# A change to a kernel

A Trainium2 kernel in Tile for eight cores. Each change is traced through the code before it is run; then its result is given, and at the end why.

## The inputs

From the reference program:

~~~python
D_MODEL = 1024
BATCH = 1
SEQ = 256
DEPTH = 2
D_MIX = D_MODEL
GLA_WIDTH = D_MODEL // 4
N_GLA_HEADS = 4
GLA_DV = GLA_WIDTH // N_GLA_HEADS
GLA_DK = GLA_DV // 2
GLA_Q = N_GLA_HEADS * GLA_DK
GLA_V = N_GLA_HEADS * GLA_DV
GLA_RANK = 16
GATE_TEMP = 16.0
GLA_CHUNK = 64
DIFF_WIDTH = D_MODEL // 2
DIFF_DQK = 64
N_DIFF_HEADS = DIFF_WIDTH // (2 * DIFF_DQK)
DIFF_DV = 2 * DIFF_DQK
DIFF_QK = N_DIFF_HEADS * 2 * DIFF_DQK
DIFF_V = N_DIFF_HEADS * DIFF_DV
Q_BLOCK = 128
NUM_BUCKETS = 32
MAX_DISTANCE = 128
CONV_CH = D_MODEL // 4
CONV_K = 31
D_FF = 2816
PLE_DIM = 256
NORM_EPS = 1e-6
IN_SPLIT_SIZES = (GLA_Q, GLA_Q, GLA_V, GLA_V, GLA_RANK, GLA_RANK,
                  DIFF_QK, DIFF_QK, DIFF_V, CONV_CH, CONV_CH)
D_IN = GLA_Q * 2 + GLA_V * 2 + GLA_RANK * 2 + DIFF_QK * 2 + DIFF_V + CONV_CH * 2
kernel_name = "hybrid_gla_diffattn_conformer_encoder"
~~~

The reference program's inputs, by name, type and shape, before any split over the cores:

~~~text
x: bfloat16 [1, 256, 1024]
p: bfloat16 [2, 1, 256, 256]
ffn1_norm: bfloat16 [2, 1024]
ffn1_w_gate: bfloat16 [2, 1024, 2816]
ffn1_w_up: bfloat16 [2, 1024, 2816]
ffn1_w_down: bfloat16 [2, 2816, 1024]
mix_norm: bfloat16 [2, 1024]
w_in: bfloat16 [2, 1024, 2848]
w_out: bfloat16 [2, 1024, 1024]
gla_gk_up_f: bfloat16 [2, 16, 128]
gla_gk_bias_f: bfloat16 [2, 128]
gla_gk_up_b: bfloat16 [2, 16, 128]
gla_gk_bias_b: bfloat16 [2, 128]
gla_out_norm: bfloat16 [2, 64]
diff_q_norm: bfloat16 [2, 64]
diff_k_norm: bfloat16 [2, 64]
diff_lambda: bfloat16 [2, 4, 64]
diff_out_norm: bfloat16 [2, 128]
rel_bias: bfloat16 [32, 4, 2]
conv_dw_w: bfloat16 [2, 31, 256]
conv_dw_b: bfloat16 [2, 256]
conv_norm_g: bfloat16 [2, 256]
conv_norm_b: bfloat16 [2, 256]
ffn2_norm: bfloat16 [2, 1024]
ffn2_w_gate: bfloat16 [2, 1024, 2816]
ffn2_w_up: bfloat16 [2, 1024, 2816]
ffn2_w_down: bfloat16 [2, 2816, 1024]
ple_norm: bfloat16 [2, 1024]
ple_w_gate: bfloat16 [2, 1024, 1024]
ple_w_proj: bfloat16 [2, 256, 1024]
~~~

## The kernel

This version passes the check below.

~~~python
import math
import numpy as np
import ml_dtypes
import concourse.bass as bass
from concourse import mybir
BF = mybir.dt.bfloat16
F32 = mybir.dt.float32
A = mybir.AluOpType
F = mybir.ActivationFunctionType
AX = mybir.AxisListType
MESH = ("core_a", "core_b", "hbm")
HEAD = ("core_a", "core_b")
G8 = [list(range(8))]
EPS = 1e-6
def input_shard_spec():
    return {
        "x": (None, MESH, None),
        "p": (None, None, MESH, None),
        "ffn1_w_gate": (None, None, MESH),
        "ffn1_w_up": (None, None, MESH),
        "ffn1_w_down": (None, MESH, None),
        "ffn2_w_gate": (None, None, MESH),
        "ffn2_w_up": (None, None, MESH),
        "ffn2_w_down": (None, MESH, None),
        "gla_gk_up_f": (None, None, HEAD),
        "gla_gk_up_b": (None, None, HEAD),
        "gla_gk_bias_f": (None, HEAD),
        "gla_gk_bias_b": (None, HEAD),
        "rel_bias": (None, HEAD, None),
    }
def _bucket(rel):
    n = np.abs(rel)
    q = np.log(np.maximum(n, 1).astype(np.float32) / np.float32(8)) / np.float32(math.log(16.0))
    large = 8 + (q.astype(np.float32) * np.float32(8)).astype(np.int32)
    large = np.minimum(large, 15)
    return (rel > 0).astype(np.int32) * 16 + np.where(n < 8, n, large)
def _bf(a):
    return np.ascontiguousarray(np.asarray(a, np.float32).astype(ml_dtypes.bfloat16))
def _constants():
    eye = np.eye(128)
    blk = np.kron(np.eye(2), np.ones((64, 64))) / 64
    rep = np.zeros((128, 128))
    for r in range(32):
        rep[r, r::32] = 1
    mats = np.concatenate(
        [eye, np.full((128, 128), 1 / 1024), np.full((128, 128), 1 / 128), blk, np.full((128, 128), 1 / 256), rep,
         eye - 1 / 256, np.full((128, 128), -1 / 256)], 1)
    oneh = np.zeros((32, 512))
    for i in range(511):
        oneh[_bucket(np.array(255 - i)), i] = 1
    tok = np.arange(256)
    own = np.zeros((128, 256))
    dirs = np.zeros((4, 128, 1024 + 16))
    for m in range(4):
        g = slice(32 * m, 32 * m + 32)
        inside = (tok // 64 == m)
        own[g] = inside
        after, before = tok // 64 > m, tok // 64 < m
        dirs[0, g, 0:256], dirs[0, g, 256:512] = after, inside
        dirs[1, g, 0:256], dirs[1, g, 256:512] = inside, before
    for pr in range(2):
        j = 128 * pr + np.arange(128)
        dirs[0, :, 512 + 256 * pr:768 + 256 * pr] = tok[None, :] >= j[:, None]
        dirs[1, :, 512 + 256 * pr:768 + 256 * pr] = tok[None, :] <= j[:, None]
    for d, sg in ((0, 1.0), (1, -1.0)):
        dirs[d, :, 1024] = sg
        dirs[d, :, 1025] = (np.arange(128) % 32) // 16 == d
        dirs[d, d, 1026] = 1
        dirs[d + 2] = dirs[d]
        dirs[d, :, 1027] = 1
        dirs[d + 2, :, 1028] = 1
    return _bf(mats), _bf(oneh), _bf(own), _bf(dirs)
def kernel(tc, ins, outs):
    nc = tc.nc
    pid = nc.partition_id()
    head = pid // 2
    par = pid % 2
    c_mats, c_oneh, c_own, c_dirs = _constants()
    d_mats = nc.inline_tensor(c_mats, name="c_mats")
    d_oneh = nc.inline_tensor(c_oneh, name="c_oneh")
    d_own = nc.inline_tensor(c_own, name="c_own")
    d_dirs = nc.inline_tensor(c_dirs, name="c_dirs")
    d_bias = nc.dram_tensor("bias_scr", [2, 512], BF, kind="Internal")
    import contextlib
    with contextlib.ExitStack() as st:
        cp = st.enter_context(tc.sbuf_pool(name="cp", bufs=1))
        wf = st.enter_context(tc.sbuf_pool(name="wf", bufs=2))
        wm = st.enter_context(tc.sbuf_pool(name="wm", bufs=1))
        ap = st.enter_context(tc.sbuf_pool(name="ap", bufs=2))
        mp = st.enter_context(tc.sbuf_pool(name="mp", bufs=1))
        xp = st.enter_context(tc.sbuf_pool(name="xp", bufs=2))
        pw = st.enter_context(tc.psum_pool(name="pw", bufs=7))
        pj = st.enter_context(tc.psum_pool(name="pj", bufs=1))
        st.enter_context(tc.manual_schedule())
        _body(tc, nc, ins, outs, pid, head, par, cp, wf, wm, ap, mp, xp, pw, pj, d_mats, d_oneh, d_own, d_dirs, d_bias)
def _body(tc, nc, ins, outs, pid, head, par, cp, wf, wm, ap, mp, xp, pw, pj, d_mats, d_oneh, d_own, d_dirs, d_bias):
    V, S, T, P = nc.vector, nc.scalar, nc.tensor, nc.gpsimd
    mm = T.matmul
    def psum(name):
        return pw.tile([128, 512], F32, name=name, tag="ps")
    def raw(i):
        return i.ins if hasattr(i, "ins") else i
    def after(dma, inst):
        if inst is not None:
            tc.add_manual_dep(raw(dma), raw(inst).name,
                              mybir.DependencyInfo(mybir.DependencyClass.Sync, mybir.DependencyReason.DATA), reason="load slot")
    S.preload_act_table_set("natural_log_exp_and_others")
    mats = cp.tile([128, 1024], BF, name="mats")
    xin = cp.tile([32, 1024], BF, name="xin")
    grow = cp.tile([64, 128], BF, name="grow")
    gains = cp.tile([128, 4, 2, 8], BF, name="gains")
    nc.sync.dma_start(out=xin[:], in_=ins["x"][0, :, :])
    S.dma_start(out=mats[:, 0:256], in_=d_mats[:, 0:256])
    for i, k in enumerate(("ffn1_norm", "mix_norm", "ffn2_norm", "ple_norm")):
        (nc.sync, S)[i % 2].dma_start(out=grow[16 * i:16 * i + 16, :], in_=ins[k].rearrange("l (b p) -> (l b) p", b=8))
    S.dma_start(out=mats[:, 256:1024], in_=d_mats[:, 256:1024])
    ident, o1024, o128, blk64, o256, rep, cen, ncen = (mats[:, 128 * i:128 * i + 128] for i in range(8))
    eps = cp.tile([128, 1], F32, name="eps")
    V.memset(eps[:], EPS)
    weights = {}
    def stage_ffn(l, which):
        wg = wf.tile([128, 8, 352], BF, name="wg", tag="wg")
        wu = wf.tile([128, 8, 352], BF, name="wu", tag="wu")
        wd = wf.tile([128, 3, 1024], BF, name="wd", tag="wd")
        weights[which, l] = (wg, wu, wd)
        def gu(t, k):
            src = ins[f"{which}_w_{k}"][l].rearrange("(b p) f -> p b f", b=8)
            return lambda g, eng=nc.sync: after(eng.dma_start(out=t[:], in_=src), g)
        def down(g):
            src = ins[f"{which}_w_down"][l]
            after(nc.sync.dma_start(out=wd[:, 0:2, :], in_=src[0:256, :].rearrange("(t p) f -> p t f", p=128)), g)
            after(nc.sync.dma_start(out=wd[0:96, 2, :], in_=src[256:352, :]), g)
        return dict(g=gu(wg, "gate"), u=gu(wu, "up"), d=down)
    def stage_mix(l):
        w = ins["w_in"][l].rearrange("(b p) f -> p b f", b=8)
        wo = ins["w_out"][l]
        t = dict(
            gq=wm.tile([128, 8, 32], BF, name="w_gq"), gk=wm.tile([128, 8, 32], BF, name="w_gk"),
            low=wm.tile([128, 8, 32], BF, name="w_low"), go=wm.tile([128, 8, 256], BF, name="w_go"),
            dq=wm.tile([128, 8, 128], BF, name="w_dq"), dk=wm.tile([128, 8, 128], BF, name="w_dk"),
            v=wm.tile([128, 8, 192], BF, name="w_v"), cv=wm.tile([128, 8, 512], BF, name="w_cv"),
            od=wm.tile([128, 4, 1024], BF, name="w_od"), og=wm.tile([128, 2, 1024], BF, name="w_og"),
            oc=wm.tile([128, 2, 1024], BF, name="w_oc"), gqr=wm.tile([128, 8, 4, 32], BF, name="w_gqr"))
        weights["mix", l] = t
        def ld(dst, src):
            return lambda g: after(nc.sync.dma_start(out=dst, in_=src), g)
        return dict(
            go=ld(t["go"][:], w[:, :, 512:768]),
            low=ld(t["low"][:], w[:, :, 768:800]),
            gq=ld(t["gq"][:], w[:, :, bass.ds(head * 32, 32)]),
            gk=ld(t["gk"][:], w[:, :, bass.ds(head * 32 + 128, 32)]),
            dk=ld(t["dk"][:], w[:, :, bass.ds(head * 128 + 1312, 128)]),
            dq=ld(t["dq"][:], w[:, :, bass.ds(head * 128 + 800, 128)]),
            v0=ld(t["v"][:, :, 0:64], w[:, :, bass.ds(head * 64 + 256, 64)]),
            v1=ld(t["v"][:, :, 64:192], w[:, :, bass.ds(head * 128 + 1824, 128)]),
            ca=ld(t["cv"][:, :, 0:256], w[:, :, 2336:2592]),
            cg=ld(t["cv"][:, :, 256:512], w[:, :, 2592:2848]),
            oc=ld(t["oc"][:], wo[768:1024, :].rearrange("(t p) f -> p t f", p=128)),
            od=ld(t["od"][:], wo[256:768, :].rearrange("(t p) f -> p t f", p=128)),
            og=ld(t["og"][:], wo[0:256, :].rearrange("(t p) f -> p t f", p=128)))
    def stage_ple(l):
        g = wm.tile([128, 8, 1024], BF, name="w_pg", tag="w_pg")
        q = wm.tile([128, 2, 1024], BF, name="w_pp")
        weights["ple", l] = (g, q)
        src = ins["ple_w_gate"][l].rearrange("(b p) f -> p b f", b=8)
        def piece(i):
            return lambda s: after(nc.sync.dma_start(out=g[:, 2 * i:2 * i + 2, :], in_=src[:, 2 * i:2 * i + 2, :]), s)
        out = {f"g{i}": piece(i) for i in range(4)}
        out["q"] = lambda s: after(nc.sync.dma_start(out=q[:], in_=ins["ple_w_proj"][l].rearrange("(b p) f -> p b f", b=2)), s)
        return out
    def run(st, keys, g=None):
        for k in keys.split():
            st[k](g)
    f1 = [None, None]
    f2 = [None, None]
    mx = [None, None]
    pl = [None, None]
    f1[0] = stage_ffn(0, "ffn1")
    run(f1[0], "g")
    cw = cp.tile([68, 256], BF, name="cw")
    nrows = cp.tile([8, 128], BF, name="nrows")
    dirs = cp.tile([128, 1040], BF, name="dirs")
    own = cp.tile([128, 256], BF, name="own")
    oneh = cp.tile([32, 512], BF, name="oneh")
    relb = cp.tile([32, 2], BF, name="relb")
    upr = cp.tile([32, 2, 32], BF, name="upr")
    brow = cp.tile([2, 2, 32], BF, name="brow")
    lamt = cp.tile([128, 2, 4, 64], BF, name="lamt")
    pin = cp.tile([32, 2, 256], BF, name="pin")
    tab = cp.tile([2, 512], BF, name="tab")
    d = nc.sync.dma_start
    V.memset(nrows[:], 0.0)
    d(out=cw[0:62, :], in_=ins["conv_dw_w"].rearrange("l k c -> (l k) c"))
    for i, k in enumerate(("conv_dw_b", "conv_norm_g", "conv_norm_b")):
        d(out=cw[62 + 2 * i:64 + 2 * i, :], in_=ins[k][:, :])
    d(out=oneh[:], in_=d_oneh[:, :])
    d(out=relb[:], in_=ins["rel_bias"][:, 0, :])
    d(out=upr[0:16, :, :], in_=ins["gla_gk_up_f"].rearrange("l r d -> r l d"))
    d(out=upr[16:32, :, :], in_=ins["gla_gk_up_b"].rearrange("l r d -> r l d"))
    d(out=brow[0:1, :, :], in_=ins["gla_gk_bias_f"][:, :].unsqueeze(0))
    d(out=brow[1:2, :, :], in_=ins["gla_gk_bias_b"][:, :].unsqueeze(0))
    for i, k in enumerate(("diff_q_norm", "diff_k_norm")):
        for m in range(2):
            d(out=nrows[2 * i:2 * i + 2, 64 * m:64 * m + 64], in_=ins[k][:, :])
    for m in range(2):
        d(out=nrows[4:6, 64 * m:64 * m + 64], in_=ins["gla_out_norm"][:, :])
    d(out=nrows[6:8, :], in_=ins["diff_out_norm"][:, :])
    d(out=dirs[:], in_=d_dirs[bass.ds(pid % 4, 1), :, :].rearrange("o p f -> (o p) f"))
    d(out=own[:], in_=d_own[:, :])
    class Group:
        def __init__(self, outs):
            self.cm = tc.collective(replica_groups=G8, shared_outs=outs, sems=len(outs))
            self.cc = self.cm.__enter__()
            self.i = 0
        def close(self):
            self.cm.__exit__(None, None, None)
        def send(self, dst, src, **kw):
            sem = self.cc.sems[self.i]
            self.i += 1
            inc = self.cc.remote_dma_broadcast_einops(dst, src, remote_sem=sem, **kw)
            self.cc.wait_inc(sem, inc, acquire=[dst])
        def gather(self, dst, src):
            self.send(dst, src, repeat="R p f -> S p R f")
        def alltoall(self, dst, src):
            self.send(dst, src, rearrange="R p S f -> S p R f")
    scratch = pj.tile([128, 512], F32, name="scratch")
    junk = cp.tile([128, 512], BF, name="junk")
    V.memset(junk[:], 0.5)
    def warm(n):
        for _ in range(n):
            mm(scratch[:], junk[:, 0:128], junk[:], start=True, stop=True)
    def rstd_of(ss_ps, n, name, parts=128):
        ln = ap.tile([128, n], F32, name=name + "_ln")
        rs = ap.tile([128, n], F32, name=name + "_rs")
        S.activation(ln[0:parts, :], ss_ps, F.Ln, bias=eps[0:parts, :])
        S.activation(rs[0:parts, :], ln[0:parts, :], F.Exp, scale=-0.5)
        return rs
    def norm_parts(x, gi, l, xg):
        sq = ap.tile([128, 8, 16], BF, name="n_sq")
        S.activation(sq[:], x[:], F.Square)
        V.tensor_tensor(out=xg[:], in0=x[:], in1=gains[:, gi, l, :].unsqueeze(2).to_broadcast([128, 8, 16]), op=A.mult)
        ps = psum("n_ps")
        for b in range(8):
            mm(ps[:, 0:16], o1024, sq[:, b, :], start=b == 0, stop=b == 7)
        return rstd_of(ps[:, 0:16], 16, "n")
    def norm(x, gi, l, h_out):
        xg = ap.tile([128, 8, 16], F32, name="n_xg")
        rs = norm_parts(x, gi, l, xg)
        return V.tensor_tensor(out=h_out, in0=xg[:], in1=rs[:].unsqueeze(1).to_broadcast([128, 8, 16]), op=A.mult)
    def sigmoid_of(gc, shape, name):
        e = mp.tile(shape, F32, name=name + "_e")
        s = mp.tile(shape, F32, name=name + "_s")
        S.activation(e[:], gc, F.Exp, scale=-1.0)
        S.activation(e[:], e[:], F.Ln, bias=1.0)
        S.activation(s[:], e[:], F.Exp, scale=-1.0)
        return s
    hT = cp.tile([128, 10, 8, 32], BF, name="hT")
    V.memset(hT[:, 0, :, :], 0.0)
    V.memset(hT[:, 9, :, :], 0.0)
    hS = hT[:, 1:9, :, :]
    nothing = lambda *a: None
    class Ffn:
        def __init__(self, l, which, gi):
            self.l, self.gi = l, gi
            self.wg, self.wu, self.wd = weights[which, l]
            self.hF = [xp.tile([128, 8, 8, 16], BF, name=f"hF{s}") for s in range(2)]
            self.r = [xp.tile([128, 8, 128], BF, name=f"r{s}") for s in range(2)]
            self.acts = [[], []]
        def bufs(self):
            return [self.hF[0][:], self.hF[1][:], self.r[0][:], self.r[1][:]]
        def N(self, s, x, cc):
            h = ap.tile([128, 8, 16], BF, name=f"h{s}")
            norm(x, self.gi, self.l, h[:])
            cc.gather(self.hF[s][:].rearrange("p r b t -> p r (b t)"), h[:].rearrange("p b t -> p (b t)"))
        def G(self, s, tiles=(0, 1, 2), on_start=nothing, on_tile=nothing):
            for t in tiles:
                n = 128 if t < 2 else 96
                pg, pu = psum("f_pg"), psum("f_pu")
                for j, w in enumerate((self.wg, self.wu)):
                    for b in range(8):
                        i = mm((pg, pu)[j][0:n, 0:128], w[:, b, 128 * t:128 * t + n], self.hF[s][:, :, b, :], start=b == 0, stop=b == 7)
                        if t == 0 and j == 0 and b == 0:
                            on_start(i)
                gc = ap.tile([128, 128], F32, name="f_gc")
                V.tensor_scalar(out=gc[0:n, :], in0=pg[0:n, 0:128], scalar1=-43.0, scalar2=None, op0=A.max)
                e = ap.tile([128, 128], F32, name="f_e")
                S.activation(e[0:n, :], gc[0:n, :], F.Exp, scale=-1.0)
                S.activation(e[0:n, :], e[0:n, :], F.Ln, bias=1.0)
                S.activation(e[0:n, :], e[0:n, :], F.Exp, scale=-1.0)
                gu = ap.tile([128, 128], F32, name="f_gu")
                V.tensor_tensor(out=gu[0:n, :], in0=gc[0:n, :], in1=pu[0:n, 0:128], op=A.mult)
                on_tile(t)
                a = ap.tile([128, 128], BF, name=f"f_a{t}")
                V.tensor_tensor(out=a[0:n, :], in0=gu[0:n, :], in1=e[0:n, :], op=A.mult)
                self.acts[s].append((a, n))
        def D(self, s, cc):
            y = xp.tile([128, 8, 8, 16], BF, name=f"y{s}")
            dn = [psum("f_pd") for _ in range(2)]
            for t, (a, n) in enumerate(self.acts[s]):
                for b in range(8):
                    mm(dn[b // 4][:, 128 * (b % 4):128 * (b % 4) + 128], self.wd[0:n, t, 128 * b:128 * b + 128], a[0:n, :],
                       start=t == 0 and b % 4 == 0, stop=t == 2, skip_group_check=True)
                    if t == 2 and b % 4 == 3:
                        dst = y[:, :, b - 3:b + 1, :].rearrange("p s b t -> p b s t")
                        src = dn[b // 4][:].rearrange("p (b s t) -> p b s t", b=4, s=8)
                        if b == 7:
                            S.copy(out=dst, in_=src)
                        else:
                            V.tensor_copy(out=dst, in_=src)
            cc.alltoall(self.r[s][:], y[:].rearrange("p s b t -> p s (b t)"))
        def U(self, s, x, on_sum=nothing):
            ps = psum("f_sum")
            for k in range(8):
                i = mm(ps[:, 0:128], ident, self.r[s][:, k, :], start=k == 0, stop=k == 7)
                if k == 0:
                    on_sum(i)
            xn = ap.tile([128, 8, 16], F32, name=f"x{s}")
            V.scalar_tensor_tensor(out=xn[:].rearrange("p b t -> p (b t)"), in0=ps[:, 0:128], scalar=0.5,
                                   in1=x[:].rearrange("p b t -> p (b t)"), op0=A.mult, op1=A.add)
            return xn
    ones2 = cp.tile([2, 256], BF, name="ones2")
    KZ = cp.tile([128, 4, 64], BF, name="KZ")
    ysend = cp.tile([128, 8, 48], BF, name="ysend")
    V.memset(ones2[:], 1.0)
    V.memset(KZ[:], 0.0)
    V.memset(ysend[:], 0.0)
    warm(5)
    xh = [ap.tile([128, 8, 16], F32, name=f"x{s}") for s in range(2)]
    xps = pw.tile([128, 8, 32], BF, name="xps", tag="ps")
    for b in range(8):
        T.transpose(xps[:, b, :], xin[:, 128 * b:128 * b + 128], ident[0:32, 0:32])
    for s in range(2):
        V.tensor_copy(out=xh[s][:], in_=xps[:, :, 16 * s:16 * s + 16])
    gps = pw.tile([128, 64], BF, name="gps", tag="ps")
    T.transpose(gps[:], grow[:], ident[0:64, 0:64])
    V.tensor_copy(out=gains[:].rearrange("p i l b -> p (i l b)"), in_=gps[:])
    cwT = cp.tile([128, 2, 68], BF, name="cwT")
    cpar = cp.tile([128, 2, 6], F32, name="cpar")
    sg = cp.tile([128, 5], F32, name="sg")
    pT = cp.tile([128, 2, 2, 32], BF, name="pT")
    up = cp.tile([128, 2, 4, 32], BF, name="up")
    bias2 = cp.tile([2, 2, 4, 32], BF, name="bias2")
    bias = cp.tile([128, 2, 256], BF, name="bias")
    nlam = cp.tile([128, 2], F32, name="nlam")
    nT = cp.tile([128, 8], F32, name="nT")
    def setup_taps():
        ps = pw.tile([128, 2, 68], BF, name="cwps", tag="ps")
        for k in range(2):
            T.transpose(ps[:, k, :], cw[:, 128 * k:128 * k + 128], ident[0:68, 0:68])
        V.tensor_copy(out=cwT[:], in_=ps[:])
        V.tensor_copy(out=cpar[:], in_=ps[:, :, 62:68])
    def setup_bias():
        ps = psum("bps")
        mm(ps[0:2, 0:512], relb[:], oneh[:], start=True, stop=True)
        V.tensor_copy(out=tab[:], in_=ps[0:2, 0:512])
        d(out=d_bias[:, :], in_=tab[:])
    def setup_bias_read():
        for r in range(8):
            d(
                out=bias[16 * r:16 * r + 16, :, :],
                in_=bass.AP(tensor=d_bias[:, :].tensor, offset=32 * r, ap=[[1, 16], [512, 2], [1, 256 + 16]])[:, :, bass.ds(par * 16, 256)])
    def setup_rest():
        V.tensor_copy(out=sg[:], in_=dirs[:, 1024:1029])
        ps = pw.tile([128, 8], BF, name="nps", tag="ps")
        T.transpose(ps[:], nrows[:], ident[0:8, 0:8])
        V.tensor_copy(out=nT[:], in_=ps[:])
        V.tensor_scalar(out=nT[:, 0:2], in0=nT[:, 0:2], scalar1=0.125, scalar2=None, op0=A.mult)
        for l in range(2):
            li = 0.8 - 0.6 * math.exp(-0.3 * l)
            V.tensor_scalar(out=nT[:, 6 + l:7 + l], in0=nT[:, 6 + l:7 + l], scalar1=1.0 - li, scalar2=None, op0=A.mult)
        ups = psum("ups")
        mm(ups[:, 0:64], rep[0:32, :], upr[:].rearrange("r l d -> r (l d)"), start=True, stop=True)
        for l in range(2):
            V.tensor_scalar(out=up[:, l, :, :], in0=ups[:, 32 * l:32 * l + 32].unsqueeze(1).to_broadcast([128, 4, 32]),
                            scalar1=sg[:, 1:2], scalar2=None, op0=A.mult)
            V.tensor_scalar(out=bias2[:, l, :, :], in0=brow[:, l, :].unsqueeze(1).to_broadcast([2, 4, 32]),
                            scalar1=sg[0:2, 2:3], scalar2=None, op0=A.mult)
    def setup_pT():
        pps = pw.tile([128, 2, 2, 32], BF, name="pps", tag="ps")
        for l in range(2):
            for kb in range(2):
                T.transpose(pps[:, l, kb, :], pin[:, l, 128 * kb:128 * kb + 128], ident[0:32, 0:32])
        V.tensor_copy(out=pT[:], in_=pps[:])
    def setup_lambda():
        lpr = cp.tile([128, 4, 64], F32, name="lpr")
        lsm = cp.tile([128, 4], F32, name="lsm")
        lv = lamt[:].rearrange("p l (a b) d -> p (l a) b d", b=2)
        V.tensor_tensor(out=lpr[:], in0=lv[:, :, 0, :], in1=lv[:, :, 1, :], op=A.mult)
        V.tensor_reduce(out=lsm[:], in_=lpr[:], axis=AX.X, op=A.add)
        S.activation(lsm[:], lsm[:], F.Exp)
        for l in range(2):
            li = 0.8 - 0.6 * math.exp(-0.3 * l)
            V.scalar_tensor_tensor(out=nlam[:, l:l + 1], in0=lsm[:, 2 * l + 1:2 * l + 2], scalar=-li, in1=lsm[:, 2 * l:2 * l + 1],
                                   op0=A.add, op1=A.subtract)
    class Diag:
        def __init__(self, l):
            self.l = l
            self.todo = [(k, t) for k in range(2) for t in range(0, 31, 2)]
            self.dg = wm.tile([128, 2, 31, 128], BF, name="diag")
        def build(self, n, eng=None):
            for _ in range(n):
                if self.todo:
                    k, t = self.todo.pop(0 if eng is None else -1)
                    m = min(2, 31 - t)
                    (eng or V).tensor_tensor(
                        out=self.dg[:, k, t:t + m, :], in0=ident.unsqueeze(1).to_broadcast([128, m, 128]),
                        in1=cwT[:, k, 31 * self.l + t:31 * self.l + t + m].unsqueeze(2).to_broadcast([128, m, 128]), op=A.mult)
    diag = [None, None]
    def mixer_norm(x, l, s, h):
        norm(x, 1, l, h[:, :, 16 * s:16 * s + 16])
    def mixer(x, h, l, on_wait=nothing, on_start=nothing, on_sent=nothing):
        w = weights["mix", l]
        dg = diag[l].dg
        yr = mp.tile([128, 8, 48], BF, name="yr")
        cc = Group([hS, yr[:]])
        cc.gather(hS.rearrange("p r b t -> p r (b t)"), h[:].rearrange("p b t -> p (b t)"))
        sc = [psum(f"m_s{m}") for m in range(2)]
        for m in range(2):
            mm(sc[m][:, 0:256], ident, bias[:, m, ::-1], start=True, stop=False)
        zps = psum("m_z")
        z = zps[:, 0:256]
        mm(z, bias2[:, l, :, :].rearrange("p m d -> p (m d)"), ones2[:], start=True, stop=False)
        warm(6)
        on_wait()
        lps = psum("m_low")
        for i in range(2):
            for j in range(4):
                b = 2 * j + i
                ins0 = mm(lps[32 * j:32 * j + 32, 0:256], w["low"][:, b, :], hS[:, :, b, :], start=i == 0, stop=i == 1,
                          tile_position=(0, 32 * j))
                if i == 0 and j == 0:
                    on_start(ins0)
        lowT = mp.tile([128, 256], BF, name="lowT")
        S.copy(out=lowT[:], in_=lps[:, 0:256])
        dps = psum("m_qk")
        for b in range(8):
            mm(dps[:, 256:384], w["dq"][:, b, :], hS[:, :, b, bass.ds(par * 16, 16)], start=b == 0, stop=b == 7)
        mm(z, up[:, l, :, :].rearrange("p m d -> p (m d)"), lowT[:], start=False, stop=True)
        for b in range(8):
            mm(dps[:, 0:256], w["dk"][:, b, :], hS[:, :, b, :], start=b == 0, stop=b == 7)
        az = mp.tile([128, 256], F32, name="az")
        S.activation(az[:], z, F.Abs)
        S.activation(az[:], az[:], F.Exp, scale=-1.0)
        S.activation(az[:], az[:], F.Ln, bias=1.0)
        sq = mp.tile([128, 384], BF, name="m_sq")
        S.activation(sq[:], dps[:, 0:384], F.Square)
        gl = mp.tile([128, 256], F32, name="gl")
        V.scalar_tensor_tensor(out=gl[:], in0=z, scalar=0.0, in1=az[:], op0=A.min, op1=A.subtract)
        gO = mp.tile([128, 256], F32, name="gO")
        P.tensor_tensor(out=gO[:], in0=gl[:], in1=own[:], op=A.mult)
        cps = [psum("m_cg"), psum("m_ca")]
        def conv_in(i):
            for b in range(8):
                mm(cps[1 - i // 2][:, 96 * (i % 2):96 * (i % 2) + 96], w["cv"][:, b, 128 * i:128 * i + 128], hT[:, bass.ds(pid, 3), b, :],
                   start=b == 0, stop=b == 7)
        conv_in(2)
        conv_in(3)
        sps = psum("m_ss")
        mm(sps[:, 0:384], blk64, sq[:], start=True, stop=True)
        conv_in(0)
        conv_in(1)
        cg = mp.tile([128, 192], F32, name="cg")
        V.tensor_scalar(out=cg[:], in0=cps[0][:, 0:192], scalar1=-43.0, scalar2=None, op0=A.max)
        rs = rstd_of(sps[:, 0:384], 384, "m")
        cs = sigmoid_of(cg[:], [128, 192], "c")
        LF = mp.tile([128, 256], F32, name="LF")
        LR = mp.tile([128, 256], F32, name="LR")
        V.tensor_tensor_scan(out=LF[:], data0=gl[:], data1=dirs[:, 0:256], initial=0.0, op0=A.add, op1=A.mult)
        V.tensor_tensor_scan(out=LR[:, ::-1], data0=gl[:, ::-1], data1=dirs[:, 256:512][:, ::-1], initial=0.0,
                             op0=A.add, op1=A.mult)
        V.tensor_tensor(out=LF[:], in0=LF[:], in1=LR[:], op=A.subtract)
        kn = mp.tile([128, 256], BF, name="kn")
        qn = mp.tile([128, 128], BF, name="qn")
        V.scalar_tensor_tensor(out=qn[:], in0=dps[:, 256:384], scalar=nT[:, l:l + 1], in1=rs[:, 256:384], op0=A.mult, op1=A.mult)
        V.scalar_tensor_tensor(out=kn[:], in0=dps[:, 0:256], scalar=nT[:, 2 + l:3 + l], in1=rs[:, 0:256], op0=A.mult, op1=A.mult)
        E = mp.tile([128, 256], F32, name="E")
        V.scalar_tensor_tensor(out=E[:], in0=LF[:], scalar=sg[:, 0:1], in1=gO[:], op0=A.mult, op1=A.add)
        qps = psum("m_q")
        for b in range(8):
            mm(qps[:, 0:256], w["gqr"][:, b, :, :].rearrange("p m d -> p (m d)"), hS[:, :, b, :], start=b == 0, stop=b == 7)
        for b in range(8):
            for m in range(4):
                mm(qps[32 * m:32 * m + 32, 256:320], w["gk"][:, b, :], hS[:, 2 * m:2 * m + 2, b, :], start=b == 0, stop=b == 7,
                   tile_position=(0, 32 * m))
        vps = psum("m_v")
        def values(k):
            for b in range(8):
                for j in range(4):
                    mm(vps[32 * j:32 * j + 32, 192 * k:192 * k + 192], hS[:, 4 * k + j, b, :], w["v"][:, b, :],
                       start=b == 0, stop=b == 7, tile_position=(0, 32 * j))
        values(0)
        for m in range(2):
            g = slice(64 * m, 64 * m + 64)
            mm(sc[m][:, 0:256], qn[g, :], kn[g, :], start=False, stop=True)
        u = mp.tile([128, 2, 96], BF, name="u")
        V.tensor_tensor(out=u[:].rearrange("p k t -> p (k t)"), in0=cps[1][:, 0:192], in1=cs[:], op=A.mult)
        kps = psum("m_k")
        def conv_taps(k):
            for t in range(31):
                mm(kps[:, 32 * k:32 * k + 32], dg[:, k, t, :], u[:, k, 17 + t:49 + t], start=t == 0, stop=t == 30)
        values(1)
        EQ = mp.tile([128, 256], F32, name="EQ")
        WK = mp.tile([128, 64], F32, name="WK")
        S.activation(EQ[:], E[:], F.Exp, scale=1.0 / 16)
        for m in range(4):
            g = slice(32 * m, 32 * m + 32)
            S.activation(WK[g, :], E[g, 64 * m:64 * m + 64], F.Exp, scale=-1.0 / 16)
        pr = mp.tile([128, 2, 256], BF, name="pr")
        nmx = mp.tile([128, 2], F32, name="nmx")
        den = mp.tile([128, 2], F32, name="den")
        for m in range(2):
            V.tensor_reduce(out=nmx[:, m:m + 1], in_=sc[m][:, 0:256], axis=AX.X, op=A.max, negate=True)
            S.activation(pr[:, m, :], sc[m][:, 0:256], F.Exp, bias=nmx[:, m:m + 1], accum_out=den[:, m:m + 1])
        vsb = mp.tile([128, 2, 192], BF, name="vsb")
        S.copy(out=vsb[:], in_=vps[:, 0:384].rearrange("p (k f) -> p k f", k=2))
        Q = mp.tile([128, 256], BF, name="Q")
        V.tensor_tensor(out=Q[:], in0=qps[:, 0:256], in1=EQ[:], op=A.mult)
        for m in range(4):
            g = slice(32 * m, 32 * m + 32)
            V.scalar_tensor_tensor(out=KZ[g, m, :], in0=qps[g, 256:320], scalar=32.0 ** -0.5, in1=WK[g, :],
                                   op0=A.mult, op1=A.mult)
        aps = [psum("m_A0"), psum("m_A1")]
        for k in range(2):
            mm(aps[k][:, 0:256], KZ[:, 2 * k:2 * k + 2, :].rearrange("p m c -> p (m c)"), Q[:], start=True, stop=True)
        V.reciprocal(den[:], den[:])
        dsm = mp.tile([128, 2, 128], BF, name="dsm")
        V.tensor_scalar(out=dsm[:, 0, :], in0=ident, scalar1=den[:, 0:1], scalar2=None, op0=A.mult)
        V.tensor_scalar(out=dsm[:, 1, :], in0=ident, scalar1=den[:, 1:2], scalar2=nlam[:, l:l + 1], op0=A.mult, op1=A.mult)
        tps = psum("m_t")
        for k in range(2):
            for m in range(2):
                mm(tps[:, 128 * k:128 * k + 128], pr[:, m, 128 * k:128 * k + 128], dsm[:, m, :], start=m == 0, stop=m == 1)
        ops = psum("m_o")
        At = mp.tile([128, 2, 256], BF, name="At")
        for k in range(2):
            V.tensor_tensor(out=At[:, k, :], in0=aps[k][:, 0:256], in1=dirs[:, 512 + 256 * k:768 + 256 * k], op=A.mult)
            mm(ops[0:64, 0:256], vsb[:, k, 0:64], At[:, k, :], start=k == 0, stop=k == 1)
        wT = mp.tile([128, 256], BF, name="wT")
        S.copy(out=wT[:], in_=tps[:, 0:256])
        ods = psum("m_od")
        for k in range(2):
            mm(ods[:, 0:128], vsb[:, k, 64:192], wT[:, 128 * k:128 * k + 128], start=k == 0, stop=k == 1)
        V.tensor_scalar(out=ysend[64:128, :, 16:48], in0=ops[0:64, 0:256].rearrange("p (s t) -> p s t", s=8),
                        scalar1=sg[0:64, 4:5], scalar2=None, op0=A.mult)
        S.activation(ysend[0:64, :, 16:48], ops[0:64, 0:256].rearrange("p (s t) -> p s t", s=8), F.Copy, scale=sg[0:64, 3:4])
        i = V.tensor_copy(out=ysend[:, :, 0:16], in_=ods[:, 0:128].rearrange("p (s t) -> p s t", s=8))
        on_sent(i)
        conv_taps(0)
        conv_taps(1)
        c = mp.tile([128, 2, 32], BF, name="c")
        lnps = psum("m_ln")
        xq = mp.tile([128, 64], BF, name="xq")
        cc.alltoall(yr[:], ysend[:])
        cc.close()
        for k in range(2):
            V.tensor_scalar(out=c[:, k, :], in0=kps[:, 32 * k:32 * k + 32], scalar1=cpar[:, k, l:l + 1], scalar2=None, op0=A.add)
        for k in range(2):
            for k2 in range(2):
                mm(lnps[:, 32 * k:32 * k + 32], cen if k == k2 else ncen, c[:, k2, :], start=k2 == 0, stop=k2 == 1)
        S.activation(xq[:], lnps[:, 0:64], F.Square)
        for k in range(2):
            mm(lnps[:, 64:96], o256, xq[:, 32 * k:32 * k + 32], start=k == 0, stop=k == 1)
        crs = rstd_of(lnps[:, 64:96], 32, "c")
        gops = psum("m_go")
        for e in range(2):
            for b in range(8):
                mm(gops[:, 32 * e:32 * e + 32], w["go"][:, b, 128 * e:128 * e + 128], h[:, b, :], start=b == 0, stop=b == 7)
        warm(3)
        yc0 = mp.tile([128, 2, 32], F32, name="yc0")
        for k in range(2):
            V.scalar_tensor_tensor(out=yc0[:, k, :], in0=lnps[:, 32 * k:32 * k + 32], scalar=cpar[:, k, 2 + l:3 + l], in1=crs[:], op0=A.mult, op1=A.mult)
        for k in range(2):
            V.tensor_scalar(out=yc0[:, k, :], in0=yc0[:, k, :], scalar1=cpar[:, k, 4 + l:5 + l], scalar2=-43.0, op0=A.add, op1=A.max)
        goc = mp.tile([128, 64], F32, name="goc")
        V.tensor_scalar(out=goc[:], in0=gops[:, 0:64], scalar1=-43.0, scalar2=None, op0=A.max)
        e1 = mp.tile([128, 2, 32], F32, name="y_e")
        ys = mp.tile([128, 2, 32], F32, name="y_s")
        e2 = mp.tile([128, 64], F32, name="go_e")
        gos = mp.tile([128, 64], F32, name="go_s")
        S.activation(e1[:], yc0[:], F.Exp, scale=-1.0)
        S.activation(e2[:], goc[:], F.Exp, scale=-1.0)
        S.activation(e1[:], e1[:], F.Ln, bias=1.0)
        S.activation(e2[:], e2[:], F.Ln, bias=1.0)
        S.activation(ys[:], e1[:], F.Exp, scale=-1.0)
        S.activation(gos[:], e2[:], F.Exp, scale=-1.0)
        odq = mp.tile([128, 8, 16], BF, name="odq")
        V.tensor_tensor(out=odq[:], in0=yr[:, :, 0:16], in1=yr[:, :, 0:16], op=A.mult)
        og = mp.tile([128, 2, 32], F32, name="og")
        V.tensor_reduce(out=og[:], in_=yr[:, :, 16:48].rearrange("p (j s) t -> p j t s", s=4), axis=AX.X, op=A.add)
        ogq = mp.tile([128, 2, 32], BF, name="ogq")
        V.tensor_tensor(out=ogq[:], in0=og[:], in1=og[:], op=A.mult)
        yc = mp.tile([128, 2, 32], BF, name="yc")
        V.tensor_tensor(out=yc[:], in0=yc0[:], in1=ys[:], op=A.mult)
        V.scalar_tensor_tensor(out=gos[:], in0=goc[:], scalar=nT[:, 4 + l:5 + l], in1=gos[:], op0=A.mult, op1=A.mult)
        fps = psum("m_f")
        mm(fps[:, 0:128], o128, odq[:].rearrange("p r t -> p (r t)"), start=True, stop=True)
        mm(fps[:, 128:192], blk64, ogq[:].rearrange("p j t -> p (j t)"), start=True, stop=True)
        dr = rstd_of(fps[:, 0:192], 192, "d")
        wps = psum("m_w")
        for b in range(8):
            for k in range(2):
                mm(wps[:, 32 * b:32 * b + 32], w["oc"][:, k, 128 * b:128 * b + 128], yc[:, k, :], start=b == 0 and k == 0, stop=False,
                   skip_group_check=True)
        warm(2)
        V.tensor_tensor(out=og[:].rearrange("p j t -> p (j t)"), in0=og[:].rearrange("p j t -> p (j t)"), in1=gos[:], op=A.mult)
        yd = mp.tile([128, 4, 32], BF, name="yd")
        V.scalar_tensor_tensor(out=yd[:].rearrange("p e (d t) -> p (e d) t", d=2), in0=yr[:, :, 0:16], scalar=nT[:, 6 + l:7 + l],
                               in1=dr[:, 0:128].rearrange("p (r t) -> p r t", t=16), op0=A.mult, op1=A.mult)
        yg = mp.tile([128, 2, 32], BF, name="yg")
        V.tensor_tensor(out=yg[:].rearrange("p j t -> p (j t)"), in0=og[:].rearrange("p j t -> p (j t)"), in1=dr[:, 128:192], op=A.mult)
        for b in range(8):
            for e in range(4):
                mm(wps[:, 32 * b:32 * b + 32], w["od"][:, e, 128 * b:128 * b + 128], yd[:, e, :], start=False, stop=False, skip_group_check=True)
        for b in range(8):
            for e in range(2):
                mm(wps[:, 32 * b:32 * b + 32], w["og"][:, e, 128 * b:128 * b + 128], yg[:, e, :], start=False, stop=e == 1, skip_group_check=True)
        xn = []
        for s in range(2):
            xn.append(ap.tile([128, 8, 16], F32, name=f"x{s}"))
            V.tensor_tensor(out=xn[s][:], in0=wps[:, 0:256].rearrange("p (b t) -> p b t", b=8)[:, :, 16 * s:16 * s + 16], in1=x[s][:], op=A.add)
        return xn
    def ple_proj(l):
        wp = weights["ple", l][1]
        pps = psum("p_p")
        for b in range(8):
            for k in range(2):
                mm(pps[:, 32 * b:32 * b + 32], wp[:, k, 128 * b:128 * b + 128], pT[:, l, k, :], start=k == 0, stop=k == 1)
        pv = mp.tile([128, 8, 32], F32, name="pv")
        S.copy(out=pv[:], in_=pps[:, 0:256].rearrange("p (b t) -> p b t", b=8))
        return pv
    class Ple:
        def __init__(self, l, s, x, pv):
            self.l, self.s, self.x, self.pv = l, s, x, pv
            self.xg = ap.tile([128, 8, 16], BF, name="p_xg")
            self.rs = norm_parts(x, 3, l, self.xg)
            self.ps = psum("p_g")
        def gate(self, bs, on_start=nothing):
            wg = weights["ple", self.l][0]
            for b in bs:
                for k in range(8):
                    i = mm(self.ps[:, 16 * b:16 * b + 16], wg[:, k, 128 * b:128 * b + 128], self.xg[:, k, :], start=k == 0, stop=k == 7)
                    if b == 0 and k == 0:
                        on_start(i)
        def finish(self, out=None):
            gc = ap.tile([128, 8, 16], F32, name="p_gc")
            V.tensor_tensor(out=gc[:], in0=self.ps[:, 0:128].rearrange("p (b t) -> p b t", b=8),
                            in1=self.rs[:].unsqueeze(1).to_broadcast([128, 8, 16]), op=A.mult)
            V.tensor_scalar(out=gc[:], in0=gc[:], scalar1=-43.0, scalar2=None, op0=A.max)
            g = sigmoid_of(gc[:], [128, 8, 16], "p")
            V.tensor_tensor(out=g[:], in0=g[:], in1=self.pv[:, :, 16 * self.s:16 * self.s + 16], op=A.mult)
            if out is None:
                xn = ap.tile([128, 8, 16], F32, name=f"x{self.s}")
                out = xn[:]
            else:
                xn = None
            V.tensor_tensor(out=out, in0=self.x[:], in1=g[:], op=A.add)
            return xn
    def replicate_gq(l):
        w = weights["mix", l]
        P.tensor_copy(out=w["gqr"][:], in_=w["gq"][:].unsqueeze(2).to_broadcast([128, 8, 4, 32]))
    def first_ffn(l, ff, cc, x, sent, tile_a, tile_b, start_a):
        ff.G(0, on_start=start_a, on_tile=tile_a)
        ff.D(0, cc)
        ff.G(1, on_start=lambda i: run(mx[l], "gq gk cg ca", i), on_tile=tile_b)
        ff.D(1, cc)
        cc.close()
        sent()
        h = ap.tile([128, 8, 32], BF, name="h_mix")
        xn = [None, None]
        xn[0] = ff.U(0, x[0])
        mixer_norm(xn[0], l, 0, h)
        warm(4)
        xn[1] = ff.U(1, x[1])
        mixer_norm(xn[1], l, 1, h)
        return xn, h
    diag[0] = Diag(0)
    mx[0] = stage_mix(0)
    ff = Ffn(0, "ffn1", 0)
    cc = Group(ff.bufs())
    ff.N(0, xh[0], cc)
    ff.N(1, xh[1], cc)
    f1[0]["u"](None, S)
    warm(8)
    def tile_a0(t):
        if t == 0:
            setup_taps()
            setup_bias()
            diag[0].build(10, P)
        elif t == 1:
            setup_rest()
    def start_a0(i):
        run(f1[0], "d", i)
        run(mx[0], "low dq dk", i)
    def sent0():
        replicate_gq(0)
        setup_bias_read()
        d(out=pin[:], in_=ins["p"][:, 0, :, :].rearrange("l t f -> t l f"))
        d(out=lamt[:], in_=ins["diff_lambda"][:, :, :].partition_broadcast(128))
        diag[0].build(6)
    x, h = first_ffn(0, ff, cc, xh, sent0, tile_a0, lambda t: diag[0].build(1), start_a0)
    for l in range(2):
        f2[l] = stage_ffn(l, "ffn2")
        pl[l] = stage_ple(l)
        def start_mix(i, l=l):
            run(mx[l], "v0 v1 go oc od og", i)
            run(f2[l], "g", i)
        def sent_mix(i, l=l):
            run(f2[l], "u d", i)
            run(pl[l], "g0", i)
        def wait_mix(l=l):
            diag[l].build(32)
            if l == 0:
                setup_lambda()
        x = mixer(x, h, l, on_wait=wait_mix, on_start=start_mix, on_sent=sent_mix)
        ff = Ffn(l, "ffn2", 2)
        bufs = ff.bufs()
        if l == 0:
            f1[1] = stage_ffn(1, "ffn1")
            nx = Ffn(1, "ffn1", 0)
            bufs = bufs + nx.bufs()
        else:
            xb = mp.tile([128, 8, 32], BF, name="xb")
            ot = mp.tile([128, 8, 256], BF, name="ot")
            bufs = bufs + [ot[:]]
        cc = Group(bufs)
        ff.N(0, x[0], cc)
        ff.N(1, x[1], cc)
        warm(7)
        ff.G(0, on_start=lambda i: run(pl[l], "q g1 g2", i))
        ff.D(0, cc)
        if l == 0:
            setup_pT()
        pv = ple_proj(l)
        ff.G(1, tiles=(0, 1), on_start=lambda i: run(pl[l], "g3", i))
        xa = ff.U(0, x[0], on_sum=(lambda i: run(f1[1], "g u", i)) if l == 0 else nothing)
        pa = Ple(l, 0, xa, pv)
        ff.G(1, tiles=(2,))
        ff.D(1, cc)
        pa.gate(range(8), on_start=(lambda i: run(f1[1], "d", i)) if l == 0 else nothing)
        xa = pa.finish(None if l == 0 else xb[:, :, 0:16])
        xc = ff.U(1, x[1])
        pb = Ple(l, 1, xc, pv)
        pb.gate(range(4))
        if l == 0:
            nx.N(0, xa, cc)
        pb.gate(range(4, 8))
        xc = pb.finish(None if l == 0 else xb[:, :, 16:32])
        if l == 0:
            nx.N(1, xc, cc)
            mx[1] = stage_mix(1)
            diag[1] = Diag(1)
            x, h = first_ffn(1, nx, cc, [xa, xc], lambda: (replicate_gq(1), diag[1].build(8)), lambda t: diag[1].build(1),
                             lambda t: diag[1].build(1), lambda i: run(mx[1], "low dq dk", i))
    tp = psum("o_t")
    for k in range(2):
        for j in range(4):
            mm(tp[32 * j:32 * j + 32, 128 * k:128 * k + 128], xb[:, 2 * j + k, :], ident, start=True, stop=True, tile_position=(0, 32 * j))
    xo = mp.tile([128, 256], BF, name="xo")
    S.copy(out=xo[:, 0:128], in_=tp[:, 0:128])
    V.tensor_copy(out=xo[:, 128:256], in_=tp[:, 128:256])
    cc.gather(ot[:], xo[:])
    cc.close()
    for j in range(4):
        (nc.sync, S)[j % 2].dma_start(out=outs[0][0].rearrange("(r t) f -> t r f", t=32)[:, :, 256 * j:256 * j + 256],
                                      in_=ot[32 * j:32 * j + 32, :, :])
~~~

## The check

Each version is built for the chip and then run in the instruction-level simulator with its race detector on. The run must end, and the outputs must be finite and agree with the reference within bounds. A version can fail by a data race, a semaphore race, a deadlock, NaN or inf, wrong values, a read of memory that it has not written, or a refusal by the build. The simulator fills memory that was never written with NaN and refuses most reads of bytes that still belong to an earlier tile. Tile gives a tile its slot at its first write; tiles of one tag take their slots in the order in which the code first writes them, while other ready work may be reordered; a deadlock over slots is found when the kernel is built. The race detector takes semaphore waits and drains, with what follows from them, as order. Queue order serves between TensorE's matmuls and transposes, except in the row-tile case below; on another engine it does not order a compute instruction's write after an earlier compute instruction's read, whatever the distance. It also counts as data races, when nothing orders them, two engines on one PSUM bank and 32-partition quadrant, reads included; two matmuls from different row tiles of one tiling mode into one bank and quadrant; and two Pool instructions in which different Q7 cores both read or both write the same 16 partitions, the cores being counted from each operand's start partition. A wait on an engine's compute instruction covers its earlier compute instructions. Most reads of SBUF or PSUM bytes last written under another tensor's name are refused, padding included.

## Change 1, to the kernel above

~~~diff
--- before.py
+++ after.py
@@ -139,7 +139,7 @@
             low=wm.tile([128, 8, 32], BF, name="w_low"), go=wm.tile([128, 8, 256], BF, name="w_go"),
             dq=wm.tile([128, 8, 128], BF, name="w_dq"), dk=wm.tile([128, 8, 128], BF, name="w_dk"),
             v=wm.tile([128, 8, 192], BF, name="w_v"), cv=wm.tile([128, 8, 512], BF, name="w_cv"),
-            od=wm.tile([128, 4, 1024], BF, name="w_od"), og=wm.tile([128, 2, 1024], BF, name="w_og"),
+            od=wm.tile([128, 4, 1024], BF, name="w_od", tag="w_od"), og=wm.tile([128, 2, 1024], BF, name="w_og"),
             oc=wm.tile([128, 2, 1024], BF, name="w_oc"), gqr=wm.tile([128, 8, 4, 32], BF, name="w_gqr"))
         weights["mix", l] = t
         def ld(dst, src):
@@ -265,40 +265,55 @@
             self.wg, self.wu, self.wd = weights[which, l]
             self.hF = [xp.tile([128, 8, 8, 16], BF, name=f"hF{s}") for s in range(2)]
             self.r = [xp.tile([128, 8, 128], BF, name=f"r{s}") for s in range(2)]
-            self.acts = [[], []]
+            self.acts = [None, None]
         def bufs(self):
             return [self.hF[0][:], self.hF[1][:], self.r[0][:], self.r[1][:]]
         def N(self, s, x, cc):
             h = ap.tile([128, 8, 16], BF, name=f"h{s}")
             norm(x, self.gi, self.l, h[:])
             cc.gather(self.hF[s][:].rearrange("p r b t -> p r (b t)"), h[:].rearrange("p b t -> p (b t)"))
-        def G(self, s, tiles=(0, 1, 2), on_start=nothing, on_tile=nothing):
-            for t in tiles:
-                n = 128 if t < 2 else 96
-                pg, pu = psum("f_pg"), psum("f_pu")
-                for j, w in enumerate((self.wg, self.wu)):
+        def G(self, s, on_start=nothing, fill=nothing):
+            spans = ((0, 256, 128), (256, 352, 96))
+            pg = [psum("f_pg"), psum("f_pg")]
+            pu = [psum("f_pu"), psum("f_pu")]
+            gc, e, gu = [], [], []
+            def project(w, ps, i):
+                lo, hi, n = spans[i]
+                for j in range(lo, hi, n):
                     for b in range(8):
-                        i = mm((pg, pu)[j][0:n, 0:128], w[:, b, 128 * t:128 * t + n], self.hF[s][:, :, b, :], start=b == 0, stop=b == 7)
-                        if t == 0 and j == 0 and b == 0:
-                            on_start(i)
-                gc = ap.tile([128, 128], F32, name="f_gc")
-                V.tensor_scalar(out=gc[0:n, :], in0=pg[0:n, 0:128], scalar1=-43.0, scalar2=None, op0=A.max)
-                e = ap.tile([128, 128], F32, name="f_e")
-                S.activation(e[0:n, :], gc[0:n, :], F.Exp, scale=-1.0)
-                S.activation(e[0:n, :], e[0:n, :], F.Ln, bias=1.0)
-                S.activation(e[0:n, :], e[0:n, :], F.Exp, scale=-1.0)
-                gu = ap.tile([128, 128], F32, name="f_gu")
-                V.tensor_tensor(out=gu[0:n, :], in0=gc[0:n, :], in1=pu[0:n, 0:128], op=A.mult)
-                on_tile(t)
-                a = ap.tile([128, 128], BF, name=f"f_a{t}")
-                V.tensor_tensor(out=a[0:n, :], in0=gu[0:n, :], in1=e[0:n, :], op=A.mult)
-                self.acts[s].append((a, n))
+                        k = mm(ps[i][0:n, j - lo:j - lo + 128], w[:, b, j:j + n], self.hF[s][:, :, b, :], start=b == 0, stop=b == 7)
+                        if w is self.wg and j == 0 and b == 0:
+                            on_start(k)
+            for i in range(2):
+                project(self.wg, pg, i)
+                n, c = spans[i][2], 256 >> i
+                gc.append(ap.tile([128, c], F32, name=f"f_gc{i}"))
+                e.append(ap.tile([128, c], F32, name=f"f_e{i}"))
+                gu.append(ap.tile([128, c], F32, name=f"f_gu{i}"))
+                V.tensor_scalar(out=gc[i][0:n, :], in0=pg[i][0:n, 0:c], scalar1=-43.0, scalar2=None, op0=A.max)
+            for src, fn, kw in ((gc, F.Exp, dict(scale=-1.0)), (e, F.Ln, dict(bias=1.0)), (e, F.Exp, dict(scale=-1.0))):
+                for i in range(2):
+                    n = spans[i][2]
+                    S.activation(e[i][0:n, :], src[i][0:n, :], fn, **kw)
+            for i in range(2):
+                project(self.wu, pu, i)
+            acts = []
+            for i in range(2):
+                n, c = spans[i][2], 256 >> i
+                V.tensor_tensor(out=gu[i][0:n, :], in0=gc[i][0:n, :], in1=pu[i][0:n, 0:c], op=A.mult)
+                if i == 0:
+                    fill()
+                a = ap.tile([128, c], BF, name=f"f_a{i}")
+                V.tensor_tensor(out=a[0:n, :], in0=gu[i][0:n, :], in1=e[i][0:n, :], op=A.mult)
+                for j in range(c // 128):
+                    acts.append((a[0:n, 128 * j:128 * j + 128], n))
+            self.acts[s] = acts
         def D(self, s, cc):
             y = xp.tile([128, 8, 8, 16], BF, name=f"y{s}")
             dn = [psum("f_pd") for _ in range(2)]
             for t, (a, n) in enumerate(self.acts[s]):
                 for b in range(8):
-                    mm(dn[b // 4][:, 128 * (b % 4):128 * (b % 4) + 128], self.wd[0:n, t, 128 * b:128 * b + 128], a[0:n, :],
+                    mm(dn[b // 4][:, 128 * (b % 4):128 * (b % 4) + 128], self.wd[0:n, t, 128 * b:128 * b + 128], a,
                        start=t == 0 and b % 4 == 0, stop=t == 2, skip_group_check=True)
                     if t == 2 and b % 4 == 3:
                         dst = y[:, :, b - 3:b + 1, :].rearrange("p s b t -> p b s t")
@@ -658,10 +673,10 @@
     def replicate_gq(l):
         w = weights["mix", l]
         P.tensor_copy(out=w["gqr"][:], in_=w["gq"][:].unsqueeze(2).to_broadcast([128, 8, 4, 32]))
-    def first_ffn(l, ff, cc, x, sent, tile_a, tile_b, start_a):
-        ff.G(0, on_start=start_a, on_tile=tile_a)
+    def first_ffn(l, ff, cc, x, sent, fill_a, fill_b, start_a):
+        ff.G(0, on_start=start_a, fill=fill_a)
         ff.D(0, cc)
-        ff.G(1, on_start=lambda i: run(mx[l], "gq gk cg ca", i), on_tile=tile_b)
+        ff.G(1, on_start=lambda i: run(mx[l], "gq gk cg ca", i), fill=fill_b)
         ff.D(1, cc)
         cc.close()
         sent()
@@ -669,7 +684,7 @@
         xn = [None, None]
         xn[0] = ff.U(0, x[0])
         mixer_norm(xn[0], l, 0, h)
-        warm(4)
+        warm(1)
         xn[1] = ff.U(1, x[1])
         mixer_norm(xn[1], l, 1, h)
         return xn, h
@@ -680,14 +695,14 @@
     ff.N(0, xh[0], cc)
     ff.N(1, xh[1], cc)
     f1[0]["u"](None, S)
-    warm(8)
-    def tile_a0(t):
-        if t == 0:
-            setup_taps()
-            setup_bias()
-            diag[0].build(10, P)
-        elif t == 1:
-            setup_rest()
+    warm(4)
+    def fill_a0():
+        setup_taps()
+        setup_bias()
+        diag[0].build(10, P)
+    def fill_b0():
+        setup_rest()
+        diag[0].build(2)
     def start_a0(i):
         run(f1[0], "d", i)
         run(mx[0], "low dq dk", i)
@@ -697,7 +712,7 @@
         d(out=pin[:], in_=ins["p"][:, 0, :, :].rearrange("l t f -> t l f"))
         d(out=lamt[:], in_=ins["diff_lambda"][:, :, :].partition_broadcast(128))
         diag[0].build(6)
-    x, h = first_ffn(0, ff, cc, xh, sent0, tile_a0, lambda t: diag[0].build(1), start_a0)
+    x, h = first_ffn(0, ff, cc, xh, sent0, fill_a0, fill_b0, start_a0)
     for l in range(2):
         f2[l] = stage_ffn(l, "ffn2")
         pl[l] = stage_ple(l)
@@ -720,8 +735,8 @@
             bufs = bufs + nx.bufs()
         else:
             xb = mp.tile([128, 8, 32], BF, name="xb")
-            ot = mp.tile([128, 8, 256], BF, name="ot")
-            bufs = bufs + [ot[:]]
+            ot = wm.tile([128, 4, 1024], BF, name="ot", tag="w_od")[:].rearrange("p a (c f) -> p (a c) f", f=256)[:, 0:8, :]
+            bufs = bufs + [ot]
         cc = Group(bufs)
         ff.N(0, x[0], cc)
         ff.N(1, x[1], cc)
@@ -731,10 +746,9 @@
         if l == 0:
             setup_pT()
         pv = ple_proj(l)
-        ff.G(1, tiles=(0, 1), on_start=lambda i: run(pl[l], "g3", i))
+        ff.G(1, on_start=lambda i: run(pl[l], "g3", i))
         xa = ff.U(0, x[0], on_sum=(lambda i: run(f1[1], "g u", i)) if l == 0 else nothing)
         pa = Ple(l, 0, xa, pv)
-        ff.G(1, tiles=(2,))
         ff.D(1, cc)
         pa.gate(range(8), on_start=(lambda i: run(f1[1], "d", i)) if l == 0 else nothing)
         xa = pa.finish(None if l == 0 else xb[:, :, 0:16])
@@ -749,8 +763,8 @@
             nx.N(1, xc, cc)
             mx[1] = stage_mix(1)
             diag[1] = Diag(1)
-            x, h = first_ffn(1, nx, cc, [xa, xc], lambda: (replicate_gq(1), diag[1].build(8)), lambda t: diag[1].build(1),
-                             lambda t: diag[1].build(1), lambda i: run(mx[1], "low dq dk", i))
+            x, h = first_ffn(1, nx, cc, [xa, xc], lambda: (replicate_gq(1), diag[1].build(8)), lambda: diag[1].build(2),
+                             lambda: diag[1].build(2), lambda i: run(mx[1], "low dq dk", i))
     tp = psum("o_t")
     for k in range(2):
         for j in range(4):
@@ -758,7 +772,7 @@
     xo = mp.tile([128, 256], BF, name="xo")
     S.copy(out=xo[:, 0:128], in_=tp[:, 0:128])
     V.tensor_copy(out=xo[:, 128:256], in_=tp[:, 128:256])
-    cc.gather(ot[:], xo[:])
+    cc.gather(ot, xo[:])
     cc.close()
     for j in range(4):
         (nc.sync, S)[j % 2].dma_start(out=outs[0][0].rearrange("(r t) f -> t r f", t=32)[:, :, 256 * j:256 * j + 256],
~~~

### Trace

1. Hunks in order.
 - `w_od` gets an explicit tag in `wm` (bufs 1).
 - `Ffn.G` is rewritten. It uses four `psum` tiles (tag "ps", 7 slots), new `ap` tags `f_gc0/1`, `f_e0/1`, `f_gu0/1` and `f_a0/1`, and one `fill()` call instead of `on_tile`. `acts` now holds APs.
 - `D` takes `a` directly.
 - `first_ffn` takes fills, and its `warm(4)` becomes `warm(1)`.
 - `warm(8)` becomes `warm(4)`. `setup_rest` moves from G(0) to G(1).
 - `ot` moves from `mp` to the `w_od` slot, as an AP of [128, 8, 256].
 - `G(1)` of ffn2 is no longer split around `U(0)`.
 - The final gather takes `ot`.

2. `project` indices. For i=0 the span is (0, 256, 128), so j = 0 and 128, with outputs at columns 0:128 and 128:256 on 128 partitions. For i=1 it is (256, 352, 96), so j = 256 only, with output `[0:96, 0:128]` and weights 256:352. The moving operand is 8×16 = 128 columns. 256 fp32 columns take 1 KiB of a 2 KiB bank. The widths `256 >> i` are 256 and 128, which match the reads.

3. Does the second `start` in bank `pg[0]` (j=128) damage the first group? The Trainium skill's PSUM page says `first_mm` clears bits over the bank, not data, and loss occurs only when the first group still has matmuls to come. The first group ends with `stop=b == 7` before j=128 begins, so columns 0:128 keep their sums.

4. Is any PSUM bank shared by two engines at once? `gc[0]` reads `pg[0]` after both of its groups, through the tile dependency. PE meanwhile writes `pg[1]`, another tile and so another bank. `gu[0]` may read `pu[0]` while PE writes `pu[1]`, again another bank. All four tiles are distinct, so no collision arises.

5. Slots of tag "ps". First writes run pg0, pg1, pu0, pu1, then in G(0) the fill's `cwps` and `bps`, or in G(1) `nps` and `ups`. That makes six of seven live at worst within a G. `pu[1]` is read by `gu[1]`, which follows the fill on V. Could the fill wait for a slot that only `gu[1]` frees? pg0 and pg1 are freed by `gc` reads ahead of the fill on V. The two `f_pd` tiles of D(0) are read by V and S copies that precede G(1)'s instructions in code. Every older holder's reader comes earlier in code, so no cycle forms.

6. Activation chain. The tuple gives gc→e Exp, e→e Ln(+1), e→e Exp, for i=0 and then i=1 in each round. That is exp(-ln(1+exp(-g))), the sigmoid, as before. `gu` is gc times `pu`, with one PSUM input and one SBUF input, both from partition 0. `a` is gu times e, both starting at partition 0, so there is no quadrant mismatch.

7. `acts`: i=0 yields `a[0:128, 0:128]` and `a[0:128, 128:256]`, and i=1 yields `a[0:96, 0:128]` with n=96. `D` enumerates t=0, 1, 2 against `wd[0:n, t]`. The shapes and the feature order agree, and `stop=t == 2` still lands on the last entry. `f_a0/1` have two buffers for s=0 and s=1. The passes are G(0), D(0), G(1), D(1), so the older tile has been consumed before a third is written.

8. `on_start`: the test `w is self.wg and j == 0 and b == 0` holds once, at the very first matmul, because j starts at 256 for i=1. The load hooks fire once, as before.

9. `setup_rest` moved later. It writes `sg`, `nT`, `up` and `bias2`. The first reads outside `setup_rest` are in `mixer` (`bias2` at the z matmul, `up`, then `nT` and `sg`), after `first_ffn` returns. `setup_taps` stays in G(0)'s fill, just ahead of `diag[0].build(10, P)`, which reads `cwT`. `setup_bias` still precedes `setup_bias_read` in `sent0`.

10. Diag counts for layer 0: 10 popped from the end, 2 from the front in `fill_b0`, 6 in `sent0`, leaving 14, which `build(32)` finishes under `if self.todo`. Layer 1 builds 2+2+8 and the rest in `wait_mix`. All 32 pieces exist before `conv_taps`.

11. `ot`: `[:].rearrange("p a (c f) -> p (a c) f", f=256)` has a=4 with step 1024 and c=4 with step 256, so they merge to 16 rows of 256. `0:8` takes the first 4096 bytes contiguously. `gather` writes [128, 8, 256] whole, from eight ranks of 256. The final DMAs read only that region, so the unwritten half of the tile is never read.

12. Can a peer's write to `ot` reach a core still reading `w_od` of layer 1? The `od` matmuls feed `wps`, then `xn`, then `ff.N` and this core's hF gather. A peer sends `xo` only after its `U`, which consumes the r data that this core sends from `D`, after that norm. Thus each remote write follows the old reads by semaphore waits, apart from the slot release that Tile derives. The internals of `tc.collective` are not printed, but `yr` and `hF` are remote targets in reused slots by the same interface. Slot order is od0, od1, ot, as the code writes them.

13. Space. Growth is 2×(3×1536+768) − 2×(3×512+3×256) = 10752 − 4608 = 6144 B, less 4096 B for `ot`, so +2048 B. The total per partition, with small tiles padded to 32 B:
 - cp: about 24000
 - wf: 2×17408 = 34816
 - wm: 39424+20480+15872 = 75776
 - ap: 2×13952 = 27904
 - mp: about 23360
 - xp: 2×12288 = 24576
 
 The sum is 210432 B. The skill's SBUF page gives about 208 KiB usable, which is 212992 B. About 2.5 KiB remains; had `ot` stayed in `mp`, it would not have fitted.

14. Unsplit G(1) in ffn2: PE order is now G(1), `U(0)`, Ple norm, `D(1)`. `U(0)` waits for peers' `D(0)`, which precedes it on every core, so no mutual wait appears. `on_sum` loads of `f1[1]` go to the wf slot of ffn1 layer 0, long finished.

15. The `warm` changes only drop repeats into `scratch`, which nothing reads.

16. Weighing: no fault was found. The riskiest new access is the remote write into the `w_od` slot, closed by the causal chain from `wps` through `ff.N` and `D` to the peer's `xo`. Next is the tight SBUF sum, which fits by about 2.5 KiB. A pass is forecast.

Verdict before the run: it passes the check (chance of passing: 87 in 100).

### Result

The version passed the check.

## Why change 1 passed

A near version was refused by the build:

~~~text
ValueError: Not enough space for pool "xp" with 24 kb per partition, max_allocated=0 in MemoryType.SB. There was 22.34375 kb per partition left
Pool allocated at kernel.py:104
~~~

From that version to this one:

~~~diff
--- before.py
+++ after.py
@@ -140,5 +140,5 @@
             dq=wm.tile([128, 8, 128], BF, name="w_dq"), dk=wm.tile([128, 8, 128], BF, name="w_dk"),
             v=wm.tile([128, 8, 192], BF, name="w_v"), cv=wm.tile([128, 8, 512], BF, name="w_cv"),
-            od=wm.tile([128, 4, 1024], BF, name="w_od"), og=wm.tile([128, 2, 1024], BF, name="w_og"),
+            od=wm.tile([128, 4, 1024], BF, name="w_od", tag="w_od"), og=wm.tile([128, 2, 1024], BF, name="w_og"),
             oc=wm.tile([128, 2, 1024], BF, name="w_oc"), gqr=wm.tile([128, 8, 4, 32], BF, name="w_gqr"))
         weights["mix", l] = t
@@ -736,6 +736,6 @@
         else:
             xb = mp.tile([128, 8, 32], BF, name="xb")
-            ot = mp.tile([128, 8, 256], BF, name="ot")
-            bufs = bufs + [ot[:]]
+            ot = wm.tile([128, 4, 1024], BF, name="ot", tag="w_od")[:].rearrange("p a (c f) -> p (a c) f", f=256)[:, 0:8, :]
+            bufs = bufs + [ot]
         cc = Group(bufs)
         ff.N(0, x[0], cc)
@@ -773,5 +773,5 @@
     S.copy(out=xo[:, 0:128], in_=tp[:, 0:128])
     V.tensor_copy(out=xo[:, 128:256], in_=tp[:, 128:256])
-    cc.gather(ot[:], xo[:])
+    cc.gather(ot, xo[:])
     cc.close()
     for j in range(4):
~~~

The change could most easily have broken on SBUF space. The wider `G` tiles in `ap` cost 10752 B where the old ones cost 4608 B, which is 6144 B more per partition.

The near version differs from this one in where `ot` lives: `ot = mp.tile([128, 8, 256], BF, name="ot")` takes 4096 B of its own. The message says pool "xp" needed 24 KiB and 22.34375 KiB were left, so it was 1696 B short. `xp` is the last SBUF pool opened, so it meets the shortage.

Here `ot` is a [128, 4, 1024] tile with `tag="w_od"` in `wm`, the tag now also given to `od`. The two have the same 8192 B shape and share one slot (`bufs=1`), so `wm` does not grow and `mp` loses 4096 B. That leaves 4096 − 1696 = 2400 B spare.

The sharing holds because layer 1's `od` matmuls feed `wps`, then `xn`, then `ff.N`. A peer's final send needs `r` data from this core's `D`, which follows that norm.

The deciding rule, that tiles of one tag share `bufs` slots, comes from Tile's pool semantics; the shortage comes from the message.

The trace in hindsight. The forecast was right, and step 13 decided it: it named the space limit and that `ot` left in `mp` "would not have fitted", which the message confirms. Its exact parts recount (10752 − 4608 = 6144; `wm` 75776; `ap` 27904; `xp` 24576). Step 13's "About 2.5 KiB remains" is 160 B high: its sum leaves 2560 B, while the message gives 2400 B, 2.34 KiB. Its `cp` and `mp` totals, marked "about", also recount (24000 and 23360 with each tile padded to 32 B), so the gap lies in the 212992 B taken as usable, which the skill's page gives only as about 208 KiB. Step 1 is wrong in one detail: the tags `f_a0` and `f_a1` are not new, since the old `G` already named its tiles `f"f_a{t}"`; `f_a0` is only widened.

Step 12 rests partly on left-out lines, the internals of `tc.collective`; its causal chain needs from them only that a core's later reads of a buffer named in `acquire=` wait for the announced count. The pass settles the simulator's side of the slot-reuse doubt; how the chip behaves is not run.

To carry over. When a change widens tiles in a double-buffered SBUF pool, sum all pools per partition; where another tile is moved into an existing tag's slot to pay for it, check that every earlier reader of that slot, on this core, precedes the peers' remote write.
